# A change to a kernel

A Trainium2 kernel in raw Bass. Each change is traced through the code before it is run; then its result is given, and at the end why.

## The inputs

From the reference program:

~~~python
D_MODEL = 2048
BATCH = 1
SEQ = 256
DEPTH = 1
GRID_W = 64
CTX_LEN = 256
EPS = 1e-6
RWKV_HEADS = 16
RWKV_HEAD = 64
RWKV_DIM = RWKV_HEADS * RWKV_HEAD
DECAY_LORA = 96
AAA_LORA = 96
GATE_LORA = 256
N_DIR = 2
DECAY_SCALE = math.exp(-0.5)
LNX_EPS = 64e-5
MLA_HEADS = 16
Q_LORA = 512
KV_LORA = 512
QK_NOPE = 128
QK_ROPE = 64
V_HEAD = 128
ROPE_THETA = 10000.0
ATTN_SCALE = (QK_NOPE + QK_ROPE) ** -0.5
Q_BLOCK = 128
D_FF = 5632
CONV_W = 3
N_BRANCH = 2
RWKV_IN = 3 * RWKV_DIM + N_DIR * DECAY_LORA + N_DIR * AAA_LORA + GATE_LORA
MLA_IN = Q_LORA + KV_LORA + QK_ROPE
GATE_IN = N_BRANCH * D_MODEL
D_IN = RWKV_IN + MLA_IN + GATE_IN
RWKV_SPLITS = [RWKV_DIM, 2 * RWKV_DIM, 3 * RWKV_DIM,
               3 * RWKV_DIM + N_DIR * DECAY_LORA,
               3 * RWKV_DIM + N_DIR * (DECAY_LORA + AAA_LORA)]
DEPTH_2 = 2
D_POOL = D_MODEL // 2
D_ATTN = D_MODEL // 2
D_MIX = D_POOL + D_ATTN
POOL_WINDOWS = (2, 4, 8, 16)
N_POOL_GROUPS = len(POOL_WINDOWS)
O_POOL_V = 0
def setup_inputs(seed=0):
    out = dict(first_inputs(seed))
    for name, value in second_inputs(seed + 1).items():
        if name != "x":
            out[name + "_2"] = value
    return out
def setup_inputs(seed=0):
    import zlib
    import numpy as np
    out = dict(_drawn_inputs(seed))
    spreads = {}
    factors = {'norm_mix_pre': 4.66,
     'norm_mix_post': 8.0,
     'norm_ffn_pre': 6.715,
     'norm_ffn_post': 8.0,
     'rwkv_k_k': 46.211,
     'rwkv_k_a': 6.018,
     'rwkv_lnx_w': 38.494,
     'rwkv_lnx_b': 37.079,
     'mla_q_norm': 8.0,
     'mla_kv_norm': 8.0,
     'gate_b': 8.0,
     'ffn_conv_b': 8.0,
     'norm_w_2': 4.159,
     'pool_scale_2': 6.495,
     'q_norm_w_2': 8.0,
     'k_norm_w_2': 8.0,
     'lambda_q1_2': 3.711,
     'lambda_k1_2': 23.709,
     'lambda_k2_2': 7.969,
     'subln_w_2': 42.324}
    for name, (base, spread) in spreads.items():
        noise = np.random.default_rng([zlib.crc32(name.encode()), seed]).standard_normal(out[name].shape)
        drawn = base * np.exp(spread * noise) if base else spread * noise
        out[name] = __import__('jax').numpy.asarray(drawn.astype(out[name].dtype))
    for name, factor in factors.items():
        out[name] = (out[name] * factor).astype(out[name].dtype)
    return out
~~~

## The kernel

This version passes the check below. Parts that the changes do not touch are left out, as marked.

~~~python
from contextlib import ExitStack
import numpy as np
import concourse.bass as bass
from concourse import mybir
F32 = mybir.dt.float32
F32R = mybir.dt.float32r
ACT = mybir.ActivationFunctionType
ALU = mybir.AluOpType
AX = mybir.AxisListType
P = 128
D = 2048
DC = D // P
TOK = 256
T2 = 2 * TOK
N = 512
# ... lines 16 to 28 left out
RAW = 4
HL = 4
LA = 3
ADA_RAW = 3
ADA_HEAD = 8
HALF = D // 2
# ... lines 35 to 41 left out
def _bases():
# ... lines 43 to 46 left out
        c, b, d = c + n * nc_, b + n * nb, d + n * nd
# ... lines 48 to 58 stand in the diff
       ("subln", 2), ("lambda", 8)]
# ... lines 60 to 111 left out
    first = [masks[0], masks[0].T]
# ... lines 113 to 124 left out
    half, row = np.arange(P) // 64, np.arange(P) % 32
# ... lines 126 to 131 left out
def at(labels, label, it=0, base=0):
# ... lines 133 to 135 left out
        self.eng, self.sem, self.n = eng, sem, 0
    def then(self, ins):
        ins.then_inc(self.sem, 1)
        self.n += 1
        self.eng.wait_ge(self.sem, self.n)
def build(nc, A, out):
    ctx = ExitStack()
    with ctx:
        def sem(name):
            return ctx.enter_context(nc.semaphore(name))
        SBUF0 = 16512
        def sb(name, shape, kb, dt=F32):
            return nc.alloc_sbuf_tensor_at(name, shape, dt, offset=SBUF0 + int(kb * 1024))
        psum = ctx.enter_context(nc.psum_tensor("psum", [P, 8, 512], F32))
        PS = [psum[:, i, :] for i in range(8)]
        raw = sb("raw", [P, RAW, 2, N], 0)
        whi = sb("whi", [P, HL, N], 16, F32R)
        wlo = sb("wlo", [P, HL, N], 24, F32R)
        ada_raw = [sb(f"ada_raw{i}", [P, 2, N], kb) for i, kb in enumerate((32, 36, 60.5))]
        red_raw = [sb(f"red_raw{i}", [P, HALF], 32 + 4 * i) for i in range(2)]
# ... lines 156 to 167 left out
        smx = sb("smx", [P, 16], 69.375)
        spare = sb("spare", [P, 1], 69.625)
# ... lines 170 to 175 stand in the diff
        nap0 = sb("nap0", [P, 4, T2], 32)
        nacc0 = sb("nacc0", [P, T2], D0 + 134)
        ckvhi = sb("ckvhi", [P, 4, T2], D0 + 64, F32R)
        ckvlo = sb("ckvlo", [P, 4, T2], D0 + 72, F32R)
# ... lines 180 to 204 left out
        cond_l = sb("cond_l", [P, 2, D], D0 + 121.75)
        junk_l = sb("junk_l", [P, 2, HALF], D0 + 113.75)
        wl = sb("wl", [P, 2, T2], D0 + 64)
# ... lines 208 to 250 left out
        y_all = sb("y_all", [P, 9, TOK], D0 + 128)
        g_rwkv = sb("g_rwkv", [P, DC, TOK], D0 + 0)
# ... lines 253 to 264 stand in the diff
        nap3 = sb("nap3", [P, 4, TOK], D0 + 83)
        nsqw = sb("nsqw", [P, 2, 4, TOK], D0 + 105.75)
# ... lines 267 to 276 left out
        xall = sb("xall", [P, DC, T2], D0 + 104)
        nap6 = sb("nap6", [P, 4, T2], D0 + 64)
        nacc6 = sb("nacc6", [P, T2], D0 + 72)
        nsq6 = sb("nsq6", [P, 2, T2], D0 + 84)
        nrs6 = sb("nrs6", [P, T2], D0 + 80)
# ... lines 282 to 292 stand in the diff
# ... lines 293 to 298 left out
        stmp = sb("stmp", [P, 4, T2], 32)
        pw = sb("pw", [P, 4, 2, 256], D0 + 120)
        xp = sb("xp", [P, 4, 2, TOK + 32], D0 + 128)
# ... lines 302 to 305 left out
        def H(name, rows=slice(0, P)):
            return hcon[rows, HOFF[name]:HOFF[name] + dict(HEAD_CONST)[name]]
        def V(name, i=0, n=1):
            return vec[:, VOFF[name] + i:VOFF[name] + i + n]
        def Vd(name, i, n=1):
            return vec[:, bass.ds(VOFF[name] + i, n)]
# ... lines 312 to 320 left out
        blk_free = sem("blk_free")
# ... lines 322 to 328 left out
        red_in = [sem(f"red_in{i}") for i in range(2)]
        red_done = sem("red_done")
        cond_in = sem("cond_in")
# ... lines 332 to 337 stand in the diff
# ... lines 338 to 383 left out
# ... lines 384 to 389 stand in the diff
# ... lines 390 to 449 left out
        XT, CKV, CQ, WO, X1, YF, X2, X3 = range(8)
        Q0 = [0, 16, 20, 24, 31, 47, 54, 74, 90]
        M0 = [0, 1, 5, 9, 25, 41, 48, 80, 85]
# ... lines 453 to 458 left out
        cond_keep = nc.dram_tensor("cond_keep", (P, 2, D), F32, kind="Internal").ap()
# ... lines 460 to 462 left out
        def _(sp):
            def seg(view, c0, lc0, nch):
                for r in range(nch // 2):
                    lc = lc0 + 2 * r
                    src = view(r)
                    c = c0 + lc
                    if not isinstance(c, int) or c >= 2 * RAW:
                        sp.wait_ge(w_lo, c - 2 * RAW + 2)
                    slot = (lc // 2) % RAW
                    sp.dma_start(raw[:, slot, :, 0:src.shape[2]], src).then_inc(raw_in[slot], 16)
# ... lines 473 to 542 left out
            for k0, k1 in ((0, 4), (4, 8), (8, 12), (12, 13), (13, 14), (14, 15), (15, 16)):
                sp.wait_ge(blk_free, B0["out1"] + k1)
                sp.dma_start(out[:, k0:k1, :], xall[:, k0:k1, TOK:T2]).then_inc(out_st, 16)
            sp.wait_ge(out_st, 7 * 16)
        @block.gpsimd
# ... lines 548 to 558 stand in the diff
# ... lines 559 to 561 left out
                pool.dma_start(ada_raw[c % ADA_RAW][:, :, :], A[w][256 * kh:256 * kh + 256, bass.ds(col, N)].rearrange("(a p) n -> p a n", p=P)).then_inc(ada_in[c % ADA_RAW], 16)
# ... lines 563 to 600 left out
            def values_in(v0):
                pool.dma_start(v_t[:, :], rkv[bass.ds(v0, 1), :, :].rearrange("o p t -> p (o t)")).then_inc(v_in, 16)
# ... lines 603 to 647 left out
            pool.wait_ge(s_lo, 4)
# ... lines 649 to 665 stand in the diff
            pool.wait_ge(crow_in, 16)
            for l in range(2):
# ... lines 668 to 671 left out
                pool.dma_start(x2_keep[:, :, l * TOK:T2], xall[:, :, l * TOK:T2]).then_inc(x2_saved, 16)
                pool.wait_ge(x2_saved, 16 * l + 16)
# ... lines 674 to 679 stand in the diff
# ... lines 680 to 686 left out
        def _(pe):
# ... lines 688 to 705 left out
            def seg(c0, lc0, nch, b0, nblk, product, each=True, ready=None, between=None, parts=None, back=0):
                for k in range(nch):
                    slot = (lc0 + k) % HL
                    pe.wait_ge(w_lo, c0 + lc0 + k + 1)
                    if ready is not None:
                        pe.wait_ge(n_lo, ready + k + 1)
                    if parts and k % parts[1] == 0:
                        pe.wait_ge(s_lo, parts[0] + k // parts[1] + 1)
                    for m in range(nblk):
                        if k == 0 and callable(each):
# ... lines 716 to 724 stand in the diff
                    mm.then_inc(w_used, 1)
                    if between:
                        between(k)
# ... lines 728 to 738 stand in the diff
                if j == 0:
                    pe.wait_ge(n_std, R0[n])
                pe.matmul(PS[bank][:, 0:src.shape[-1]], ones, src, start=(j == 0), stop=(j == of - 1)).then_inc(n_mm, 1)
# ... lines 742 to 773 left out
            seg(C0["cq"], 0, 16, 0, 4, h1, each=False, between=key_steps)
            pe.wait_ge(n_lo, DC + 4)
# ... lines 776 to 786 stand in the diff
# ... lines 787 to 851 left out
            for it in range(1, 4):
                seg(C0["kv"] + it * 16, 0, 16, B0["kv"] + it * 4, 4, h2)
            for it in range(2):
# ... lines 855 to 861 stand in the diff
# ... lines 862 to 1131 left out
            def last_norm(k):
                if k == 0:
                    pe.wait_ge(rw_act, RW_ACT_END)
                    pe.matmul(PS[7][:, 0:TOK], bmean, yacc[:, :], start=True, stop=True).then_inc(rw_pe, 1)
# ... lines 1136 to 1156 stand in the diff
                total(X1, k, DC, nsq3[:, k % 2, :], 5, k + 1)
            f1 = rows(lambda k: fhi[:, k, :], lambda k: flo[:, k, :], TOK)
# ... lines 1159 to 1188 left out
            for l in range(2):
                if l == 1:
                    pe.wait_ge(n_add, DC - 1 + 11)
# ... lines 1192 to 1205 stand in the diff
# ... lines 1206 to 1308 left out
# ... lines 1309 to 1315 stand in the diff
        def _(act):
            own = Own(act, act_own)
            def hi(c0, lcs, width=N):
                for lc in lcs:
                    c = c0 + lc
                    if lc % 2 == 0:
                        act.wait_ge(raw_in[(lc // 2) % RAW], 2 * c0 + 16 * (lc // 8 + 1))
                    if not isinstance(c, int) or c >= HL:
                        act.wait_ge(w_used, c - HL + 1)
                    act.activation(whi[:, lc % HL, 0:width], raw[:, (lc // 2) % RAW, lc % 2, 0:width], ACT.Copy).then_inc(w_hi, 1)
# ... lines 1326 to 1328 left out
            def block_done(c_end, d0, m, nblk):
                if m < nblk - 1:
                    act.wait_ge(blk_done, d0 + m + 1)
                else:
                    act.wait_ge(w_used, c_end)
# ... lines 1334 to 1552 left out
            for it in range(8):
# ... lines 1554 to 1626 left out
                done(act.activation(yacc[:, :].rearrange("p (b e c) -> p b e c", e=2, c=CH), psum[:, 2:4, 0:P].rearrange("p e (b c) -> p b e c", c=CH), ACT.Copy), "yc")
                dve_at("Z16")
# ... lines 1629 to 1634 stand in the diff
                    if half == 0 and it == 0:
# ... lines 1636 to 1640 left out
                        for g in range(4):
                            split_hi(y_all[:, 1:9, :], yhi, g, 2)
# ... lines 1643 to 1665 stand in the diff
                    act.wait_ge(n_mm, M0[WO] + 4 * g - 4)
                act.activation(nsqw[:, g % 2, :, :], wo[:, 4 * g:4 * g + 4, :], ACT.Square).then_inc(n_sq, 1)
            for it in range(4):
                c = C0["wout"] + it * 16
                if it == 0:
# ... lines 1671 to 1674 left out
                    act.wait_ge(s_lo, 4 + 8 + 4)
                else:
                    hi(c, range(LA, 8))
# ... lines 1678 to 1690 stand in the diff
# ... lines 1691 to 1756 left out
            for l in range(2):
# ... lines 1758 to 1762 left out
                T = T2 if l == 0 else TOK
# ... lines 1764 to 1767 left out
                for it in range(2):
                    c = C0[f"poolv{l}"] + it * 16
                    hi(c, range(LA if it else LA + 14, 16 + LA))
                    for m in range(4):
# ... lines 1772 to 1774 left out
# ... lines 1775 to 1781 stand in the diff
                    c, d0, b = C0[f"qkv{'ab'[it]}{l}"], D1[f"qkv{'ab'[it]}{l}"], B0[f"qkv{'ab'[it]}{l}"]
                    def squares(ns):
                        for n in ns:
                            ts = slice(t0 if n < 4 else 0, T2)
# ... lines 1786 to 1789 left out
                    for i in range(3):
# ... lines 1791 to 1794 left out
                        else:
# ... lines 1796 to 1803 left out
# ... lines 1804 to 1813 stand in the diff
# ... lines 1814 to 1839 left out
                def gates(name, it):
                    for k in range(32):
# ... lines 1842 to 1846 left out
                        if it == 1 and k == 31:
                            act.wait_ge(at_dve[l], 2 * len(AT_DVE[l]))
                            act.activation(mixhi0[:, :, t0:T2], mix[:, 0:2, t0:T2], ACT.Copy).then_inc(s_hi, 1)
                        for m in range(4 if k % 16 == 15 else 0):
                            n = 16 * l + 8 * it + 4 * j + m
# ... lines 1852 to 1858 stand in the diff
# ... lines 1859 to 1884 left out
        def _(dve):
            own = Own(dve, dve_own)
            def lo(c0, lcs, width=N):
                for lc in lcs:
                    dve.wait_ge(w_hi, c0 + lc + 1)
                    dve.tensor_tensor(wlo[:, lc % HL, 0:width], raw[:, (lc // 2) % RAW, lc % 2, 0:width],
                                      whi[:, lc % HL, 0:width].bitcast(F32), ALU.subtract).then_inc(w_lo, 1)
            def reduced(n, cond, junk, acc=None):
                m, j = n // 2, n % 2
                dve.wait_ge(red_in[m % 2], 16 * (m // 2) + 16)
                if n >= 2:
# ... lines 1896 to 1901 stand in the diff
# ... lines 1902 to 1904 left out
                dst = mod[:, n:n + 4, :].rearrange("p (h m) j -> p h m j", m=2)
# ... lines 1906 to 2053 left out
            def r_shift(it, m):
                if m == 0:
                    dve.wait_ge(sh_free, it + 5)
# ... lines 2057 to 2068 stand in the diff
            for it in range(4):
# ... lines 2070 to 2108 left out
            TT, TS, STT = dve.tensor_tensor, dve.tensor_scalar, dve.scalar_tensor_tensor
# ... lines 2110 to 2289 left out
            TT, TS, STT = dve.tensor_tensor, dve.tensor_scalar, dve.scalar_tensor_tensor
            ns = [0]
            def split_lo(src, hi_, lo_, g, n=4):
# ... lines 2293 to 2295 left out
                TT(lo_[:, s, :], src[:, s, :], hi_[:, s, :].bitcast(F32), ALU.subtract).then_inc(s_lo, 1)
            def block_done(c_end, d0, m, nblk):
                if m < nblk - 1:
# ... lines 2299 to 2315 stand in the diff
                    lo(c, range(LA + 4 * j, LA + 4 * j + 4))
                    split_lo(oT, ohi, olo, (2 * it + j + 6) % 8, 2)
# ... lines 2318 to 2326 stand in the diff
                lo(c, range(LA, 8))
                if it:
# ... lines 2329 to 2337 stand in the diff
                        own.then(t)
                t.then_inc(mg_done, 1)
            lo(C0["wout"], (3, 4, 5))
# ... lines 2341 to 2351 stand in the diff
# ... lines 2352 to 2415 left out
            for n in range(4):
                lo(C0["ffn1"], range(4 * n + LA, 4 * n + 2 + LA))
                if n:
                    dve.wait_ge(n_sq, Q0[YF] + n)
                    own.then(TT(nsqy[:, n - 1, 0:2, :], nsqy[:, n - 1, 0:2, :], nsqy[:, n - 1, 2:4, :], ALU.add))
                    TT(nsqy[:, n - 1, 0, :], nsqy[:, n - 1, 0, :], nsqy[:, n - 1, 1, :], ALU.add).then_inc(yf_add, 1)
                lo(C0["ffn1"], range(4 * n + 2 + LA, 4 * n + 4 + LA))
# ... lines 2423 to 2430 stand in the diff
# ... lines 2431 to 2442 left out
                T = T2 if l == 0 else TOK
# ... lines 2444 to 2450 left out
                def window(it, m):
# ... lines 2452 to 2463 left out
                    if it == 1 and m < 2:
# ... lines 2465 to 2470 stand in the diff
                        k = it * 4 + g * 2 + j
                        TS(mix[:, k, t0:T2], PS[5 + j][:, 0:T], V("pool_scale", 8 * l + k), None, ALU.mult).then_inc(pm_done, 1)
# ... lines 2473 to 2477 left out
# ... lines 2478 to 2483 stand in the diff
                        for b in bs:
                            g = V("qn_2" if b < 4 else "kn_2", l)
                            dve.wait_ge(at_act[l], at(AT_ACT[l], f"sq{b}", it))
                            dve.wait_ge(at_pe[l], at(AT_PE[l], f"r{b // 2}", it))
# ... lines 2488 to 2512 stand in the diff
# ... lines 2513 to 2515 left out
                def attention(it, k):
# ... lines 2517 to 2544 left out
                    if k == SPREAD_AT[l]:
                        for h in range(4):
                            n = it * 4 + 8 + h
                            dve.wait_ge(at_pe[l], at(AT_PE[l], f"co{h}", it))
                            done(STT(mix[:, n, t0:T2], mix[:, n, t0:T2], sub2[:, l:l + 1], PS[4 + h][:, t0:T2], ALU.mult, ALU.mult), f"fo{h}", it)
                def gates(name, it):
# ... lines 2551 to 2556 stand in the diff
                        if l == 1:
                            attention(it, k)
# ... lines 2559 to 2564 stand in the diff
                            ns[0] += 1
                            dve.wait_ge(s_hi, ns[0])
# ... lines 2567 to 2575 stand in the diff
# ... lines 2576 to 2578 left out
                def out_add(it, ahead):
# ... lines 2580 to 2590 left out
                    for m in range(4):
                        block_done(c + 16, D1[f"out{l}"] + it * 3, m, 4)
                        n = bass.ds(it * 4 + m, 1)
# ... lines 2594 to 2600 stand in the diff
# ... lines 2601 to 2631 left out
    cond = np.tile(np.stack([x["c_2"].reshape(D), x["c_ctx_2"].reshape(D)])[None], (P, 1, 1))
# ... lines 2633 to 2650 left out
    A = {k: nc.dram_tensor(f"in_{k}", a.shape, F32, kind="ExternalInput").ap() for k, a in arrays.items()}
# ... lines 2652 to 2655 left out
~~~

## The check

Each version is built for the chip and then run in the instruction-level simulator with its race detector on. The run must end, and the outputs must be finite and agree with the reference within bounds. A version can fail by a data race, a semaphore race, a deadlock, NaN or inf, wrong values, a read of memory that it has not written, or a refusal by the build. The simulator fills memory that was never written with NaN and refuses most reads of bytes that still belong to an earlier tile.

## Change 1, to the kernel above

~~~diff
--- before.py
+++ after.py
@@ -48,11 +48,13 @@
     return chunk, block, done
 C0, B0, D1 = _bases()
 RED_FIRST = 8
-RED_KV0, RED_KV, RED_R, RED_GL, RED_GATE, RED_WOUT = 0, 16, 3, 0, 7, 8
+RED_KV0, RED_KV, RED_R, RED_GL, RED_GATE, RED_WOUT = 0, 16, 3, 0, 5, 5
 RED_EARLY = RED_KV0 + 3 * RED_KV + 2 * RED_R + RED_KV + RED_GL
 RED_MID = RED_EARLY + 7 * RED_GATE + 4 * RED_WOUT
 RED_ALL = 256
-RED_FFN = [11 if i < RED_ALL - RED_MID - 100 else 10 for i in range(10)]
+RED_VALUES, RED_HEADS = 8, (8, 18, 10)
+RED_LATE = RED_ALL - RED_VALUES - sum(RED_HEADS)
+RED_FFN = [(RED_LATE - RED_MID) * (i + 1) // 10 - (RED_LATE - RED_MID) * i // 10 for i in range(10)]
 VEC = [("b_ada", 96), ("mix_pre", 16), ("mix_post", 16), ("ffn_pre", 16), ("ffn_post", 16), ("gate_b", 32),
        ("conv_w0", 44), ("conv_w1", 44), ("conv_w2", 44), ("conv_b", 44), ("q_norm", 4), ("kv_norm", 4),
        ("mu", 30), ("b_ada_2", 96), ("norm_2", 32), ("pool_scale", 16), ("qn_2", 2), ("kn_2", 2),
@@ -170,6 +172,7 @@
         D0 = 70
         hhi = sb("hhi", [P, 2, DC, TOK], D0 + 0, F32R)
         hlo = sb("hlo", [P, 2, DC, TOK], D0 + 32, F32R)
+        h_two = sb("h_two", [P, 2, 2, DC, TOK], D0 + 0, F32R)
         xT = sb("xT", [P, DC, T2], D0 + 96)
         nsq0 = sb("nsq0", [P, 2, T2], D0 + 128)
         nrs0 = sb("nrs0", [P, T2], D0 + 132)
@@ -253,12 +256,16 @@
         g_mla = sb("g_mla", [P, DC, TOK], D0 + 32)
         yhi = sb("yhi", [P, 8, TOK], D0 + 64, F32R)
         ylo = sb("ylo", [P, 8, TOK], D0 + 72, F32R)
+        y_two = sb("y_two", [P, 2, 8, TOK], D0 + 64, F32R)
         ohi = sb("ohi", [P, DC, TOK], D0 + 16, F32R)
         olo = sb("olo", [P, DC, TOK], D0 + 48, F32R)
+        o_two = sb("o_two", [P, 2, 2, DC, TOK], D0 + 16, F32R)
         mrg = sb("mrg", [P, DC, TOK], D0 + 105.75)
         mhi = sb("mhi", [P, DC, TOK], D0 + 0, F32R)
         mlo = sb("mlo", [P, DC, TOK], D0 + 32, F32R)
+        m_two = sb("m_two", [P, 2, 2, DC, TOK], D0 + 0, F32R)
         wo = sb("wo", [P, DC, TOK], D0 + 64)
+        o_sum = sb("o_sum", [P, 4, TOK], D0 + 64)
         cf = sb("cf", [P, DC], 69.4375)
         nsq3 = sb("nsq3", [P, 2, TOK], D0 + 80)
         nrs3 = sb("nrs3", [P, TOK], D0 + 82)
@@ -282,11 +289,16 @@
         mix = sb("mix", [P, DC, T2], D0 + 64)
         mixhi = sb("mixhi", [P, DC, T2], D0 + 0, F32R)
         mixlo = sb("mixlo", [P, DC, T2], D0 + 32, F32R)
+        mix_two = sb("mix_two", [P, 2, DC, T2], D0 + 0, F32R)
         qk = sb("qk", [P, 8, T2], D0 + 96)
         mixhi0 = sb("mixhi0", [P, 2, T2], D0 + 96, F32R)
         mixlo0 = sb("mixlo0", [P, 2, T2], D0 + 100, F32R)
+        mix0_two = sb("mix0_two", [P, 2, 2, T2], D0 + 96, F32R)
         v2 = sb("v2", [P, 4, N], D0 + 112)
         pr = sb("pr", [P, 3, 2, T2], D0 + 120)
+        red_tail = [sb(f"red_tail{i}", [P, HALF], D0 + 112 + 4 * i) for i in range(2)]
+        cond_t = sb("cond_t", [P, 2, D], D0 + 80)
+        junk_t = sb("junk_t", [P, HALF], 60.5)
         aTs = sb("aTs", [P, 2, 4, P], D0 + 132)
         sq2 = sb("sq2", [P, 4, T2], D0 + 120)
         rope2 = sb("rope2", [P, 2, TOK], D0 + 128)
@@ -332,6 +344,7 @@
         cond_ready = sem("cond_ready")
         cond_st = sem("cond_st")
         cond_in2 = sem("cond_in2")
+        cond_in3 = sem("cond_in3")
         sc_ready = sem("sc_ready")
         n_sq = sem("n_sq")
         n_mm = sem("n_mm")
@@ -384,6 +397,9 @@
         LAST_PE, LAST_ACT, LAST_DVE = ["mn", "vr"], ["sd"], ["ce", "out"]
         RW_END = len(FIRST_DVE) + 8 * len(RW_DVE) + len(LAST_DVE)
         SCAN = [[0, 1, 2, 3, 4, 5, 6, 7], [3, 2, 1, 0, 7, 6, 5, 4]]
+        low_out = sem("low_out")
+        silu = sem("silu")
+        gate_sg = sem("gate_sg")
         s_hi = sem("s_hi")
         s_lo = sem("s_lo")
         mg_done = sem("mg_done")
@@ -548,11 +564,11 @@
         def _(pool):
             for i in range(4):
                 pool.dma_start(xT[:, 4 * i:4 * i + 4, :], A["xT"][:, 4 * i:4 * i + 4, :]).then_inc(xT_in[i], 16)
-            def reduce_in(n0, n1):
+            def reduce_in(n0, n1, bufs=red_raw):
                 for m in range(n0 // 2, n1 // 2):
                     if m >= 2:
                         pool.wait_ge(red_done, 2 * m - 2)
-                    pool.dma_start(red_raw[m % 2][:, :], A["w_adaT"][m // 2 * P:m // 2 * P + P, m % 2 * HALF:m % 2 * HALF + HALF]).then_inc(red_in[m % 2], 16)
+                    pool.dma_start(bufs[m % 2][:, :], A["w_adaT"][m // 2 * P:m // 2 * P + P, m % 2 * HALF:m % 2 * HALF + HALF]).then_inc(red_in[m % 2], 16)
             def ada_half(w, col, it, j, kh):
                 c = 8 * j + kh
                 if not isinstance(it, int) or it > 0 or c >= ADA_RAW:
@@ -649,17 +665,17 @@
             pool.dma_start(cond_l[:, :, :], cond_keep).then_inc(cond_in2, 16)
             pool.wait_ge(ada_used, 8 * (ADA_HEAD + 24))
             pool.wait_ge(w_used, C0["gate"] + 8)
-            reduce_in(RED_EARLY, RED_EARLY + 4 + 2 * RED_GATE)
+            reduce_in(RED_EARLY, RED_EARLY + 14)
             pool.wait_ge(cond_in2, 16)
             pool.dma_start(oT[:, :, :], o_keep).then_inc(o_in, 16)
-            reduce_in(RED_EARLY + 4 + 2 * RED_GATE, RED_EARLY + 7 * RED_GATE + 4)
+            reduce_in(RED_EARLY + 14, RED_EARLY + 38)
             pool.wait_ge(o_in, 16)
             pool.wait_ge(s_lo, 4 + 8)
             pool.dma_start(x1[:, :, :], A["xT"][:, :, TOK:T2]).then_inc(x1_in, 16)
             pool.wait_ge(x1_in, 16)
-            reduce_in(RED_EARLY + 7 * RED_GATE + 4, RED_ALL)
+            reduce_in(RED_EARLY + 38, RED_LATE)
             pool.wait_ge(u_lo, 44)
-            pool.wait_ge(red_done, RED_ALL)
+            pool.wait_ge(red_done, RED_LATE)
             pool.dma_start(xall[:, :, 0:TOK], A["ctx_2T"]).then_inc(crow_in, 16)
             pool.dma_start(hcon[:, :], A["hconsts"]).then_inc(hcon_in, 16)
             pool.wait_ge(hcon_in, 16)
@@ -674,6 +690,10 @@
                 pool.wait_ge(n_lo, (3 + l) * DC + 8)
                 pool.dma_start(pw[:, :, :, :], A["pool_w"][l].rearrange("g (k p) n -> p g k n", p=P)).then_inc(pw_in, 16)
                 pool.wait_ge(pw_in, 16 * l + 16)
+                if l == 0:
+                    pool.dma_start(cond_t[:, :, :], cond_keep).then_inc(cond_in3, 16)
+                    reduce_in(RED_LATE, RED_ALL, red_tail)
+                    pool.wait_ge(cond_in3, 16)
                 pool.wait_ge(at_dve[l], 2 * len(AT_DVE[l]))
                 if l == 0:
                     pool.dma_start(xall[:, :, :], x2_keep).then_inc(x2_in, 16)
@@ -716,9 +736,9 @@
                             each(m)
                         elif k == 0 and each:
                             pe.wait_ge(blk_free, b0 + m - 3 - back)
-                        pairs, dst, first = product(m, k, slot)
-                        for i, (l, r) in enumerate(pairs):
-                            mm = pe.matmul(dst, l, r, start=(k == 0 and i == 0 and first), stop=(k == nch - 1 and i == 2),
+                        pairs, first = product(m, k, slot)
+                        for i, (dst, l, r) in enumerate(pairs):
+                            mm = pe.matmul(dst, l, r, start=(k == 0 and i == 0 and first), stop=(k == nch - 1 and i == len(pairs) - 1),
                                            skip_group_check=True)
                         if k == nch - 1 and m < nblk - 1:
                             mm.then_inc(blk_done, 1)
@@ -728,11 +748,19 @@
             def rows(xhi, xlo, T, bank=0):
                 def product(m, k, slot):
                     wh, wl = whi[:, slot, m * P:m * P + P], wlo[:, slot, m * P:m * P + P]
-                    return [(wh, xhi(k)), (wh, xlo(k)), (wl, xhi(k))], PS[bank + m][:, 0:T], True
+                    dst = PS[bank + m][:, 0:T]
+                    return [(dst, wh, xhi(k)), (dst, wh, xlo(k)), (dst, wl, xhi(k))], True
+                return product
+            def halves(x, bank=0):
+                def product(m, k, slot):
+                    wh, wl = whi[:, slot, m * P:m * P + P], wlo[:, slot, m * P:m * P + P]
+                    dst = PS[bank + m][:, :]
+                    return [(dst.rearrange("p (s t) -> p s t", t=TOK), wh, x(k)), (dst[:, 0:TOK], wl, x(k)[:, 0, :])], True
                 return product
             h2 = rows(lambda k: hhi[:, :, k, :], lambda k: hlo[:, :, k, :], T2)
             h1 = rows(lambda k: hhi[:, 1, k, :], lambda k: hlo[:, 1, k, :], TOK)
-            h1_far = rows(lambda k: hhi[:, 1, k, :], lambda k: hlo[:, 1, k, :], TOK, bank=4)
+            h1_near = halves(lambda k: h_two[:, :, 1, k, :])
+            h1_far = halves(lambda k: h_two[:, :, 1, k, :], bank=4)
             def total(n, j, of, src, bank=5, squares=None):
                 if squares:
                     pe.wait_ge(n_sq, Q0[n] + squares)
@@ -776,11 +804,13 @@
             def ukv(m, k, slot):
                 if m < 2:
                     wh, wl = whi[:, slot, m * P:m * P + P], wlo[:, slot, m * P:m * P + P]
-                    return [(wh, ckvhi[:, k, :]), (wh, ckvlo[:, k, :]), (wl, ckvhi[:, k, :])], PS[m][:, :], True
+                    dst = PS[m][:, :]
+                    return [(dst, wh, ckvhi[:, k, :]), (dst, wh, ckvlo[:, k, :]), (dst, wl, ckvhi[:, k, :])], True
                 t = m - 2
                 wh, wl = whi[:, slot, 256:512], wlo[:, slot, 256:512]
                 xh, xl = ckvhi[:, k, t * P:t * P + P], ckvlo[:, k, t * P:t * P + P]
-                return [(xh, wh), (xh, wl), (xl, wh)], PS[2 + t // 2][:, (t % 2) * 256:(t % 2) * 256 + 256], t % 2 == 0
+                dst = PS[2 + t // 2][:, (t % 2) * 256:(t % 2) * 256 + 256]
+                return [(dst, xh, wh), (dst, xh, wl), (dst, xl, wh)], t % 2 == 0
             def scores(a, u):
                 h, q0 = u // 2, (u % 2) * P
                 if u == 0:
@@ -855,7 +885,8 @@
                 seg(C0["r"] + it * 16, 0, 16, B0["r"] + it * 4, 4, h1)
             def lora(m, k, slot):
                 wh, wl_ = whi[:, slot, m * LORA:m * LORA + P], wlo[:, slot, m * LORA:m * LORA + P]
-                return [(wh, hhi[:, :, k, :]), (wh, hlo[:, :, k, :]), (wl_, hhi[:, :, k, :])], PS[m][:, :], True
+                dst = PS[m][:, :]
+                return [(dst, wh, hhi[:, :, k, :]), (dst, wh, hlo[:, :, k, :]), (dst, wl_, hhi[:, :, k, :])], True
             seg(C0["lora"], 0, 16, B0["lora"], 4, lora)
             seg(C0["gl"], 0, 16, B0["gl"], 2, h1)
             pe.wait_ge(blk_free, B0["gate"])
@@ -1136,21 +1167,21 @@
                 if k == 2:
                     pe.wait_ge(rw_dve, at(LAST_DVE, "ce", 0, RW_DVE_END))
                     pe.matmul(PS[7][:, 0:TOK], bmean, fin[:, 1, :], start=True, stop=True).then_inc(rw_pe, 1)
-            seg(C0["gate"], 0, 16, B0["gate"], 4, h1, each=gate_free, between=last_norm)
+            seg(C0["gate"], 0, 16, B0["gate"], 4, h1_near, each=gate_free, between=last_norm)
             for it in range(1, 8):
                 if it == 1:
                     pe.wait_ge(rw_dve, RW_END)
                     pe.wait_ge(rw_act, RW_ACT_END + 1)
-                seg(C0["gate"] + it * 16, 0, 16, B0["gate"] + it * 4, 4, h1_far if it % 2 else h1, back=4)
-            for name, n, xh, xl, split in (("rproj", 8, yhi, ylo, (0, 2)), ("mproj", 16, ohi, olo, (4 + 7, 16))):
+                seg(C0["gate"] + it * 16, 0, 16, B0["gate"] + it * 4, 4, h1_far if it % 2 else h1_near, back=4)
+            for name, n, x2, split in (("rproj", 8, y_two, (0, 2)), ("mproj", 16, o_two[:, :, 0, :, :], (4 + 7, 16))):
                 for it in range(4):
-                    x_ = rows(lambda k: xh[:, k, :], lambda k: xl[:, k, :], TOK, bank=it % 2 * 4)
+                    x_ = halves(lambda k: x2[:, :, k, :], bank=it % 2 * 4)
                     seg(C0[name] + it * n, 0, n, B0[name] + it * 4, 4, x_, parts=split, back=4)
             def out_steps(g):
                 for m in range(4):
                     total(WO, 4 * g + m, DC, nsqw[:, g % 2, m, :], 5, g + 1 if g < 3 else 4 + m)
             for it in range(4):
-                seg(C0["wout"] + it * 16, 0, 16, B0["wout"] + it * 4, 4, rows(lambda k: mhi[:, k, :], lambda k: mlo[:, k, :], TOK), parts=(4 + 8, 4),
+                seg(C0["wout"] + it * 16, 0, 16, B0["wout"] + it * 4, 4, halves(lambda k: m_two[:, :, 0, k, :]), parts=(4 + 8, 4),
                     between=lambda k: k == 12 and it > 0 and out_steps(it - 1))
             out_steps(3)
             for k in range(DC):
@@ -1192,14 +1223,15 @@
                     total(X3, 0, 5, nacc6[:, :])
                     for q in range(4):
                         total(X3, q + 1, 5, nsq6[:, q % 2, :], 5, 13 + q)
-                hl = h2 if l == 0 else h1
+                hl = h2 if l == 0 else h1_near
                 T = T2 if l == 0 else TOK
                 t0 = T2 - T
                 if l == 0:
                     pe.wait_ge(dn_free, 176)
                 def v_rows(m, k, slot):
                     xh, xl = hhi[:, m // 2, k, (m % 2) * P:(m % 2) * P + P], hlo[:, m // 2, k, (m % 2) * P:(m % 2) * P + P]
-                    return [(xh, whi[:, slot, :]), (xh, wlo[:, slot, :]), (xl, whi[:, slot, :])], PS[m][:, :], True
+                    dst = PS[m][:, :]
+                    return [(dst, xh, whi[:, slot, :]), (dst, xh, wlo[:, slot, :]), (dst, xl, whi[:, slot, :])], True
                 units = UNITS[l]
                 def pooled(it, k):
                     if k not in (7, 13):
@@ -1309,7 +1341,10 @@
                 heads(1)
                 gates("attng", 1)
                 pe.wait_ge(at_dve[l], 2 * len(AT_DVE[l]))
-                xm = rows(lambda k: (mixhi0 if k < 2 else mixhi)[:, k, t0:T2], lambda k: (mixlo0 if k < 2 else mixlo)[:, k, t0:T2], T)
+                if l == 0:
+                    xm = rows(lambda k: (mixhi0 if k < 2 else mixhi)[:, k, :], lambda k: (mixlo0 if k < 2 else mixlo)[:, k, :], T2)
+                else:
+                    xm = halves(lambda k: (mix0_two if k < 2 else mix_two)[:, :, k, TOK:T2])
                 for it in range(4):
                     seg(C0[f"out{l}"] + it * 16, 0, 16, B0[f"out{l}"] + it * 4, 4, xm, parts=(16 + 8 * l, 2))
         @block.scalar
@@ -1629,6 +1664,13 @@
                 chunk_decays(done)
             def split_hi(src, dst, g, n=4):
                 act.activation(dst[:, n * g:n * g + n, :], src[:, n * g:n * g + n, :], ACT.Copy).then_inc(s_hi, 1)
+            def low_half(dst, bank):
+                act.activation(dst, PS[bank][:, TOK:T2], ACT.Copy).then_inc(low_out, 1)
+            def gate_values(n):
+                for m in range(4 * n, 4 * n + 4):
+                    act.wait_ge(blk_free, B0["gate"] + m + 1)
+                    dst = (g_rwkv, g_mla)[m // 16][:, m % 16, :]
+                    act.activation(dst, dst, ACT.Sigmoid, bias=V("gate_b", m)).then_inc(gate_sg, 1)
             for half, dst in enumerate((g_rwkv, g_mla)):
                 for it in range(4):
                     c, d0 = C0["gate"] + half * 64 + it * 16, D1["gate"] + half * 12 + it * 3
@@ -1643,23 +1685,33 @@
                             hi(c, (8 + 2 * g, 9 + 2 * g))
                         hi(c, range(16, 16 + LA))
                     else:
-                        hi(c, range(LA, 16 + LA))
+                        hi(c, range(LA, LA + 2))
+                        gate_values(4 * half + it - 1)
+                        hi(c, range(LA + 2, 16 + LA))
                     for m in range(4):
                         block_done(c + 16, d0, m, 4)
-                        act.activation(dst[:, bass.ds(it * 4 + m, 1), :], PS[it % 2 * 4 + m][:, 0:TOK].unsqueeze(1), ACT.Sigmoid,
-                                       bias=Vd("gate_b", it * 4 + 16 * half + m)).then_inc(blk_free, 1)
+                        low_half(dst[:, it * 4 + m, :], it % 2 * 4 + m)
+            gate_values(7)
             act.wait_ge(w_used, C0["rproj"])
             act.wait_ge(o_in, 16)
             for it in range(4):
                 for j in range(2):
                     hi(C0["rproj"] + it * 8, range(LA + 4 * j, LA + 4 * j + 4))
                     split_hi(oT, ohi, (2 * it + j + 6) % 8, 2)
+                for m in range(4):
+                    block_done(C0["rproj"] + it * 8 + 8, D1["rproj"] + it * 3, m, 4)
+                    low_half(mrg[:, it * 4 + m, :], it % 2 * 4 + m)
             for it in range(4):
                 hi(C0["mproj"] + it * 16, range(LA, 8))
                 if it:
                     act.wait_ge(mg_done, it)
                     split_hi(mrg, mhi, it - 1)
                 hi(C0["mproj"] + it * 16, range(8, 16 + LA))
+                for m in range(4):
+                    block_done(C0["mproj"] + it * 16 + 16, D1["mproj"] + it * 3, m, 4)
+                    if it:
+                        act.wait_ge(blk_free, B0["mproj"] + it * 4 - 3 + m)
+                    low_half(o_sum[:, m, :], it % 2 * 4 + m)
             def out_squares(g):
                 act.wait_ge(blk_free, B0["wout"] + 4 * g + 4)
                 if g >= 2:
@@ -1678,13 +1730,12 @@
                     out_squares(it - 1)
                 hi(c, range(8, 16 + LA))
                 for m in range(4):
-                    if it == 3 and m == 0:
-                        act.wait_ge(n_mm, M0[WO] + 8)
                     block_done(c + 16, D1["wout"] + it * 3, m, 4)
-                    if it < 3:
-                        act.activation(wo[:, 4 * it + m, :], PS[m][:, 0:TOK], ACT.Copy).then_inc(blk_free, 1)
-                    else:
-                        act.activation(nsqw[:, 1, m, :], PS[m][:, 0:TOK], ACT.Square).then_inc(n_sq, 1)
+                    low_half(wo[:, 4 * it + m, :], m)
+            act.wait_ge(n_mm, M0[WO] + 8)
+            for m in range(4):
+                act.wait_ge(blk_free, B0["wout"] + 12 + m + 1)
+                act.activation(nsqw[:, 1, m, :], wo[:, 12 + m, :], ACT.Square).then_inc(n_sq, 1)
             act.activation(spare[:, :], C("one"), ACT.Sqrt)
             root(WO, nrs3[:, :], 5, D)
             for k in range(DC):
@@ -1775,7 +1826,7 @@
                         if l == 0:
                             act.activation(xp[:, m, :, 16:16 + TOK], PS[m][:, :].rearrange("p (s t) -> p s t", t=TOK), ACT.Copy).then_inc(blk_free, 1)
                         else:
-                            act.activation(xp[:, m, 1, 16:16 + TOK], PS[m][:, 0:TOK], ACT.Copy).then_inc(blk_free, 1)
+                            low_half(xp[:, m, 1, 16:16 + TOK], m)
                 def done(ins):
                     ins.then_inc(at_act[l], 1)
                 def heads(it):
@@ -1804,10 +1855,14 @@
                             act.wait_ge(at_pe[l], at(AT_PE[l], "n7", it))
                             done(act.activation(rs2[:, :], PS[5][:, :], ACT.Sqrt, bias=C("eps", 0, 1), scale=1.0 / 64))
                             hi(c, range(48, 48 + LA))
+                        if l == 0 and it == 0 and i == 2:
+                            act.wait_ge(red_done, RED_ALL)
                         for m in range(4):
                             block_done(c + 16 * i + 16, d0 + 3 * i, m, 4)
-                            ts = slice(t0 if i == 0 else 0, T2)
-                            dst = qk[:, 4 * i + m, ts] if i < 2 else v2[:, m, :]
+                            if l and i == 0:
+                                low_half(qk[:, m, TOK:T2], m)
+                                continue
+                            dst = qk[:, 4 * i + m, :] if i < 2 else v2[:, m, :]
                             act.activation(dst, PS[m][:, 0:dst.shape[1]], ACT.Copy).then_inc(blk_free, 1)
                         if l == 0 and it == 0 and i == 0:
                             act.wait_ge(lam_mm, 1)
@@ -1852,7 +1907,13 @@
                             block_done(c + 16, D1[f"{name}{l}"] + 3 * j, m, 4)
                             if n >= 4:
                                 act.wait_ge(sg_done, n - 3)
-                            act.activation(stmp[:, m, 0:T], PS[m][:, 0:T], ACT.Silu).then_inc(blk_free, 1)
+                            if l == 0:
+                                act.activation(stmp[:, m, 0:T], PS[m][:, 0:T], ACT.Silu).then_inc(blk_free, 1)
+                            else:
+                                low_half(stmp[:, m, 0:T], m)
+                        for m in range(4 if l and k % 16 == 15 else 0):
+                            act.wait_ge(blk_free, B0[f"{name}1"] + 4 * j + m + 1)
+                            act.activation(stmp[:, m, 0:T], stmp[:, m, 0:T], ACT.Silu).then_inc(silu, 1)
                         if l == 0 or k % 16 == 15:
                             turned(it, k)
                         attention(it, k)
@@ -1896,6 +1957,11 @@
                     dve.wait_ge(red_done, n - 1)
                 b = m // 2 + 32
                 acc = mod2[:, b, j:j + 1] if acc is None else acc[:, j:j + 1]
+                if n >= RED_LATE:
+                    dve.wait_ge(red_done, n)
+                    dve.tensor_tensor_reduce(junk[:, :], red_tail[m % 2][:, :], cond[:, j, m % 2 * HALF:m % 2 * HALF + HALF], 1.0,
+                                             acc if m % 2 else V("b_ada_2", b), ALU.mult, ALU.add, acc).then_inc(red_done, 1)
+                    return
                 dve.tensor_tensor_reduce(junk[:, n % 2, :], red_raw[m % 2][:, :], cond[:, j, m % 2 * HALF:m % 2 * HALF + HALF], 1.0,
                                          acc if m % 2 else V("b_ada_2", b), ALU.mult, ALU.add, acc).then_inc(red_done, 1)
             def ada_bias(g, mod, bias, n, cond):
@@ -2057,12 +2123,12 @@
                 shift(m, it * 4 + m, (B0["r"] + it * 4 + m + 1, it * 4 + 16 + m + 1), sh_out[:, m, 0:TOK].unsqueeze(1), True)
             def lora_shift(m):
                 shift(m, 24 + m, (B0["lora"] + m + 1, 24 + m + 1), both((wl if m < 2 else al)[:, m % 2, :]))
-            def lo_reduced(c, cond, junk, n, skip=0, width=N, after=N, shifts=None):
+            def lo_reduced(c, cond, junk, n, skip=0, width=N, after=N, shifts=None, early=16):
                 for i in range(skip, 16):
                     lo(c, (LA + i,), after if LA + i >= 16 else width)
                     if shifts and i % 2 == 1 and i < 8:
                         shifts(i // 2)
-                    for _ in range((i - skip + 1) * n // (16 - skip) - (i - skip) * n // (16 - skip)):
+                    for _ in range((i - skip + 1) * n // (early - skip) - (i - skip) * n // (early - skip) if i < early else 0):
                         reduced(lo_reduced.n, cond, junk)
                         lo_reduced.n += 1
             lo_reduced.n = 0
@@ -2299,17 +2365,26 @@
                     dve.wait_ge(blk_done, d0 + m + 1)
                 else:
                     dve.wait_ge(w_used, c_end)
+            low_n = [0]
+            def add_halves(dst, bank):
+                low_n[0] += 1
+                dve.wait_ge(low_out, low_n[0])
+                return TT(dst, dst, PS[bank][:, 0:TOK], ALU.add)
             lo(C0["gate"], (7,))
             for g in range(4):
                 split_lo(y_all[:, 1:9, :], yhi, ylo, g, 2)
                 lo(C0["gate"], (8 + 2 * g, 9 + 2 * g))
             lo(C0["gate"], range(16, 16 + LA))
-            for it in range(1, 8):
+            for it in range(8):
+                c = C0["gate"] + it * 16
                 if it == 1:
-                    lo(C0["gate"] + 16, range(LA, LA + 5))
+                    lo(c, range(LA, LA + 5))
                     dve.wait_ge(cond_in2, 16)
-                lo_reduced(C0["gate"] + it * 16, cond_l, junk_l, RED_GATE, 5 if it == 1 else 0)
-            dve.wait_ge(blk_free, B0["rproj"])
+                if it:
+                    lo_reduced(c, cond_l, junk_l, RED_GATE, 5 if it == 1 else 0, early=12)
+                for m in range(4):
+                    add_halves((g_rwkv, g_mla)[it // 4][:, it % 4 * 4 + m, :], it % 2 * 4 + m).then_inc(blk_free, 1)
+            dve.wait_ge(gate_sg, 32)
             for it in range(4):
                 c = C0["rproj"] + it * 8
                 for j in range(2):
@@ -2318,9 +2393,9 @@
                 if it == 0:
                     dve.wait_ge(s_lo, ns[0])
                 for m in range(4):
-                    block_done(c + 8, D1["rproj"] + it * 3, m, 4)
-                    n = bass.ds(it * 4 + m, 1)
-                    TT(mrg[:, n, :], PS[it % 2 * 4 + m][:, 0:TOK].unsqueeze(1), g_rwkv[:, n, :], ALU.mult).then_inc(blk_free, 1)
+                    n = it * 4 + m
+                    own.then(add_halves(mrg[:, n, :], it % 2 * 4 + m))
+                    TT(mrg[:, n, :], mrg[:, n, :], g_rwkv[:, n, :], ALU.mult).then_inc(blk_free, 1)
             dve.wait_ge(blk_free, B0["mproj"])
             for it in range(4):
                 c = C0["mproj"] + it * 16
@@ -2329,9 +2404,9 @@
                     split_lo(mrg, mhi, mlo, it - 1)
                 lo(c, range(8, 16 + LA))
                 for m in range(4):
-                    block_done(c + 16, D1["mproj"] + it * 3, m, 4)
-                    n = bass.ds(it * 4 + m, 1)
-                    TT(g_mla[:, n, :], PS[it % 2 * 4 + m][:, 0:TOK].unsqueeze(1), g_mla[:, n, :], ALU.mult).then_inc(blk_free, 1)
+                    n = it * 4 + m
+                    own.then(add_halves(o_sum[:, m, :], it % 2 * 4 + m))
+                    TT(g_mla[:, n, :], o_sum[:, m, :], g_mla[:, n, :], ALU.mult).then_inc(blk_free, 1)
                     dve.wait_ge(blk_free, B0["mproj"] + it * 4 + m + 1)
                     t = TT(mrg[:, n, :], mrg[:, n, :], g_mla[:, n, :], ALU.add)
                     if m < 3:
@@ -2341,11 +2416,10 @@
             split_lo(mrg, mhi, mlo, 3)
             dve.wait_ge(s_lo, ns[0])
             for it in range(4):
-                lo_reduced(C0["wout"] + it * 16, cond_l, junk_l, RED_WOUT, 0 if it else 3)
+                lo_reduced(C0["wout"] + it * 16, cond_l, junk_l, RED_WOUT, 0 if it else 3, early=12)
+                for m in range(4):
+                    add_halves(wo[:, 4 * it + m, :], m).then_inc(blk_free, 1)
             assert lo_reduced.n == RED_MID
-            for m in range(4):
-                dve.wait_ge(n_sq, Q0[WO] + 4 + m)
-                TS(wo[:, 12 + m, :], PS[m][:, 0:TOK], 1.0, None, ALU.mult).then_inc(blk_free, 1)
             dve.wait_ge(blk_free, B0["wout"] + 16)
             def residual(n, dst, src, g0, post, ready):
                 own.then(TT(cf[:, :], mod1[:, g0:g0 + 16, 0], V(post, 0, 16), ALU.mult))
@@ -2423,8 +2497,10 @@
                 add_up(C0["ffn1"], 0, D1["ffn1"], n)
             dve.wait_ge(dn_free, 176)
             residual(YF, lambda k: xall[:, k, TOK:T2], yffn, 80, "ffn_post", None)
-            dve.wait_ge(red_done, RED_ALL)
+            dve.wait_ge(red_done, RED_LATE)
             for l in range(2):
+                if l == 1:
+                    dve.wait_ge(red_done, RED_ALL)
                 gains(mod2, 48 * l + 16, V("norm_2", 16 * l, 16))
                 if l == 0:
                     norm_scale(X2, nrs6[:, 0:TOK])
@@ -2465,6 +2541,9 @@
                         dve.wait_ge(pw_mm, 4 * l + 2)
                     TT(pl[:, m, 0:T].rearrange("p (s t) -> p s t", t=TOK), sw[:, 1 - cur, sq_, 16:16 + TOK], x_[:, :, 16:16 + TOK], ALU.subtract).then_inc(pl_done, 1)
                     dve.wait_ge(pl_done, n + 1)
+                def values_in(it):
+                    for m in range(4):
+                        add_halves(xp[:, m, 1, 16:16 + TOK], m).then_inc(blk_free, 1)
                 def pooled(it, g):
                     dve.wait_ge(pw_mm, 4 * l + it * 2 + g + 1)
                     for j in range(2):
@@ -2478,6 +2557,10 @@
                 def done(ins, label, it):
                     ins.then_inc(at_dve[l], 1)
                     dve.wait_ge(at_dve[l], at(AT_DVE[l], label, it))
+                def late(n):
+                    for _ in range(n):
+                        reduced(lo_reduced.n, cond_t, junk_t)
+                        lo_reduced.n += 1
                 def heads(it):
                     c = C0[f"qkv{'ab'[it]}{l}"]
                     def ropes(bs):
@@ -2488,25 +2571,33 @@
                             own.then(STT(rope2[:, 0, :], qk[:, b, TOK:T2], g, cos, ALU.mult, ALU.mult))
                             own.then(TT(rope2[:, 1, :], PS[(4, 6, 7, 4)[b // 2]][:, b % 2 * TOK:b % 2 * TOK + TOK], sin, ALU.mult))
                             done(TT(qk[:, b, TOK:T2], rope2[:, 0, :], rope2[:, 1, :], ALU.add), f"t{b}", it)
+                    tails = RED_HEADS if l == 0 and it == 0 else (0, 0, 0)
                     for i in range(16):
                         lo(c, (LA + i,))
                         if it == 0:
                             pool_steps(1, i)
+                        late((i + 1) * tails[0] // 16 - i * tails[0] // 16)
                     if it == 0:
                         for i in range(2):
                             t = TS(rotw[:, i, :], rot, V(("qn_2", "kn_2")[i], l), None, ALU.mult)
                         t.then_inc(rotw_ok, 1)
+                    for m in range(4 if l else 0):
+                        add_halves(qk[:, m, TOK:T2], m).then_inc(blk_free, 1)
                     if l:
                         done(dve.memset(sq2[:, :, 0:TOK], 0.0), "z", it)
-                    lo(c, range(16 + LA, 32 + LA))
+                    for i in range(16):
+                        lo(c, (16 + LA + i,))
+                        late((i + 1) * tails[1] // 16 - i * tails[1] // 16)
                     if l == 0 and it == 0:
                         dve.wait_ge(lam_e, 1)
                         for i in range(2):
                             own.then(TT(lam[:, 4 + i:5 + i], lam[:, 2 * i:2 * i + 1], lam[:, 2 * i + 1:2 * i + 2], ALU.subtract))
                             own.then(TS(lam[:, 4 + i:5 + i], lam[:, 4 + i:5 + i], LAM_INIT[i], None, ALU.add))
-                    lo(c, range(32 + LA, 41))
-                    ropes((0, 1, 2))
-                    lo(c, range(41, 45))
+                    for i in range(32 + LA, 45):
+                        lo(c, (i,))
+                        late(tails[2] // 10)
+                        if i == 40:
+                            ropes((0, 1, 2))
                     ropes((3, 4, 5))
                     lo(c, range(45, 48))
                     ropes((6, 7))
@@ -2551,6 +2642,8 @@
                     def gated(j):
                         for m in range(4):
                             dve.wait_ge(blk_free, B0[f"{name}{l}"] + j * 4 + m + 1)
+                            if l:
+                                dve.wait_ge(silu, it * 8 + j * 4 + m + 1)
                             n = it * 8 + j * 4 + m
                             TT(mix[:, n, t0:T2], mix[:, n, t0:T2], stmp[:, m, 0:T], ALU.mult).then_inc(sg_done, 1)
                     for k in range(32):
@@ -2559,6 +2652,8 @@
                         lo(C0[f"{name}{l}"] + 16 * (k // 16), (LA + k % 16,))
                         if l == 0:
                             attention(it, k)
+                        for m in range(4 if l and k % 16 == 15 else 0):
+                            add_halves(stmp[:, m, 0:T], m).then_inc(blk_free, 1)
                         if k == 17:
                             gated(0)
                         if it == 1 and k == 31:
@@ -2567,9 +2662,17 @@
                             TT(mixlo0[:, :, t0:T2], mix[:, 0:2, t0:T2], mixhi0[:, :, t0:T2].bitcast(F32), ALU.subtract).then_inc(s_lo, 1)
                     gated(1)
                 lo(C0[f"poolv{l}"], range(LA + 14, 16 + LA))
+                if l:
+                    values_in(0)
                 for i in range(16):
                     lo(C0[f"poolv{l}"] + 16, (LA + i,))
                     pool_steps(0, i)
+                    if l == 0 and i == 8:
+                        dve.wait_ge(cond_in3, 16)
+                    if l == 0 and i >= 8:
+                        late(RED_VALUES // 8)
+                if l:
+                    values_in(1)
                 heads(0)
                 dve.wait_ge(pm_done, 8 * l + 8)
                 gates("poolg", 0)
@@ -2594,7 +2697,9 @@
                         gate = lambda j: mod2[:, bass.ds(it * 4 + 48 * l + 32 + m, 1), j:j + 1].rearrange("p a b -> p (a b)")
                         if l == 0:
                             own.then(STT(xall[:, n, 0:TOK], PS[m][:, 0:TOK].unsqueeze(1), gate(1), xall[:, n, 0:TOK], ALU.mult, ALU.add))
-                        STT(xall[:, n, TOK:T2], PS[m][:, T - TOK:T].unsqueeze(1), gate(0), xall[:, n, TOK:T2], ALU.mult, ALU.add).then_inc(blk_free, 1)
+                        else:
+                            own.then(STT(xall[:, n, TOK:T2], PS[m][:, 0:TOK].unsqueeze(1), gate(0), xall[:, n, TOK:T2], ALU.mult, ALU.add))
+                        STT(xall[:, n, TOK:T2], PS[m][:, TOK:T2].unsqueeze(1), gate(0), xall[:, n, TOK:T2], ALU.mult, ALU.add).then_inc(blk_free, 1)
                 if l == 0:
                     for it in range(4):
                         out_add(it, LA)
~~~

### Trace

1. Hunks in order.
   - Reduction counts: RED_GATE and RED_WOUT become 5; RED_VALUES, RED_HEADS and RED_LATE are new.
   - Joint views `h_two`, `y_two`, `o_two`, `m_two`, `mix_two`, `mix0_two`; buffers `o_sum`, `red_tail`, `cond_t`, `junk_t`; semaphores `cond_in3`, `low_out`, `silu`, `gate_sg`.
   - Pool: new split of `reduce_in`, plus late loads after `pw_in`.
   - PE: each pair carries its own dst; `halves` issues two matmuls (512 and 256 columns) for gate, rproj, mproj, wout and the l = 1 segments that take `hl` or `xm`.
   - ACT: `low_half` copies bank columns 256:512 to SBUF; sigmoid, silu and square move after the sum.
   - DVE: `add_halves` adds columns 0:256; late reductions; `out_add` for l = 1 adds both halves.

2. Views. `h_two` has stride 2·16·1 KiB = 32 KiB between s = 0 and 1: hhi at D0+0, hlo at D0+32. `y_two` has stride 8 KiB: 64 and 72. `o_two` starts at 16 with stride 32: 16 and 48. `m_two` gives 0 and 32, `mix_two` 0 and 32, `mix0_two` 96 and 100. All match their parts.

3. `halves` arithmetic. The first matmul puts wh·xh in columns 0:256 and wh·xl in 256:512; the second adds wl·xh to 0:256. Only k = 0, i = 0 has `start`, over the full 512 columns, so the smaller matmul accumulates on set bits. The sum of the halves is the old three products. 512 fp32 columns are one bank, which is legal.

4. Reduction counts. RED_EARLY = 48+6+16 = 70. RED_MID = 70+35+20 = 125. RED_LATE = 256−8−36 = 212. FFN shares sum to 87. Late: 8 in values, then 8, 18, and one for each of chunks 35..44 = 10; total 44, ending at 256. Pool brings n = 70..83, 84..107, 108..211. Gate reductions reach 105 before rproj, so the load for m = 53, which waits `red_done` 104, cannot block x1. The counts close.

5. Late buffers. `red_tail` at 112..120 lies on xall chunks 4..7, and `cond_t` at 80..96 on nrs6 and nsq6. Does the norm still read them? Pool waited `n_lo` ≥ 3·16+8 = 56. Earlier norms give 16+4+4+16 = 40, so 56 is the whole l = 0 norm; x2_keep was also saved, under `x2_saved`. `v2` reuses 112..120 only after ACT's `wait_ge(red_done, RED_ALL)` at i = 2. Mix chunks 8..15 follow in attention. Neighbours of `junk_t` near 60.5 are partly left out; `ada_raw[2]` already used those 4 KiB.

6. Gate handoff. For it = 0, m = 0: ACT reads PS[0][256:512] and raises `low_out` to 1; DVE waits 1, reads PS[0][0:256] and raises `blk_free`; `gate_values(0)` waits `B0+1`. ACT has moved to bank 1, so the two readers do not share a bank. For it = 1 the banks are 4..7. The last one, `gate_values(7)`, waits for 32, and DVE then waits `gate_sg` 32. No cycle: DVE's adds precede that wait.

7. `o_sum` at 64..68 covers yhi. The ACT write in mproj it = 0 follows PE's mproj blocks, which follow all rproj matmuls; the page on TensorE states that matmuls complete in program order. For it = 1, m = 0 ACT waits `B0+1`, raised by DVE's read of `o_sum[0]`. The wout write of `wo` follows PE products that need the split of mrg group 3, itself after the last `o_sum` read. Ordered.

8. mrg in rproj has changed writer. Formerly DVE alone wrote it first, after `if it == 0: dve.wait_ge(s_lo, ns[0])`. Now ACT writes first with `low_half(mrg[:, it * 4 + m, :], ...)`. What did that DVE wait protect? Its old consumer reads PS and g_rwkv and writes mrg; no split result is read. Together with the order `(2 * it + j + 6) % 8`, which takes oT groups 6, 7 first, it points to mrg chunk 0 (from D0+105.75) lying on the end of oT, chunk 15. The declaration of oT is left out, so this placement is an inference. It is coherent: `junk_l` at 113.75 is live while oT is loaded, so oT must end by there, and mproj waits for all eight splits, so the rotated order has no product to serve.

9. Is ACT ordered behind DVE's split reads? DVE at it = 0 runs lo of chunks 3..6, split_lo group 6, lo of chunks 7..10, split_lo group 7. ACT runs hi 3..6, split_hi 6, hi 7..10, split_hi 7, then `block_done`. The PE segment has n = 8; its last k waits `w_lo` for chunk 7. That lo stands after split_lo 6 on DVE but before split_lo 7. So `blk_done` and `w_used` can arrive while DVE has not read oT chunks 14, 15.

10. Could another ACT wait close it? hi for chunk 10 needs `w_used` through chunk 6. Raw data for chunks 10, 11 needs `w_lo` through chunk 3. `o_in` comes from the load. rproj parts wait only for `s_lo` up to 4, the y splits. mrg[:, 0] over chunk 15, in group 7, is not ordered through chunk 7. ACT's write at m = 0 has no edge from DVE's split_lo 7. The old DVE `s_lo` wait now stands before `add_halves`, too late for ACT's write.

11. mrg chunks 8..15 also cover `junk_l` (113.75..121.75). Those DVE writes precede the gate `blk_free` increments on DVE's strict FIFO, and ACT waited for all 32 of them in `gate_values`. The wout reductions write `junk_l` after `wait_ge(s_lo, ns[0])`. Closed.

12. wout and l = 1. For it = 3 ACT waits `M0[WO]+8` before `nsqw[:, 1]` and `blk_free` before each square. DVE's order of `low_out` uses matches ACT's: 32, 16, 16, 16, then poolv, qkv and gates. `silu` reaches 8 per it, as DVE expects with `it * 8 + j * 4 + m + 1`. `out_add` for l = 1 adds 0:TOK under `own.then`, then TOK:T2. For l = 0 the old slice T−TOK:T equals TOK:T2. Parts of attention are left out.

13. Weighing. The masks, counts and sums close. The one open access is ACT's early write of mrg chunk 0 while DVE may still read the second oT group. It rests on the inferred overlap, but a retained guard and the rotated order both indicate it. If present, nothing orders the pair, and the forecast is a data race in rproj it = 0. Values would often still be right in timing, which leaves the race detector to report it.

Verdict before the run: it fails with a data race (chance of passing: 36 in 100).

### Result

The version read memory that it had not written, or went out of bounds.

~~~text
RuntimeError: Attempt to read data for sbuf tensor h_two_73 (id: 30) accessed memory that's potentially conflicting with
  - hhi_71 (line 150, 
~~~

## Trying a fix

The message says that a read through `h_two_73` (id 30) met bytes conflicting with `hhi_71`; "line 150" belongs to `hhi_71` and is likely the allocation in `sb`, and the rest is cut. The splits write `hhi` and `hlo`, while `h1_near` reads `h_two[:, :, 1, k, :]`. The offsets agree, as step 2 found, but `h_two` is a separate allocation that nothing writes. The change set this off, and repeated it with `y_two`, `o_two`, `m_two`, `mix_two` and `mix0_two`. Each pair needs one tensor, with its two names as slices, so writer and reader share ownership. Changing only the reader would lose the joint matmul. The patch also restores on ACT the order of steps 8 to 10: 4 y splits and 2 oT splits give `s_lo` 6 before the first `mrg` write.

~~~diff
--- before.py
+++ after.py
@@ -171,7 +171,7 @@
         spare = sb("spare", [P, 1], 69.625)
         D0 = 70
-        hhi = sb("hhi", [P, 2, DC, TOK], D0 + 0, F32R)
-        hlo = sb("hlo", [P, 2, DC, TOK], D0 + 32, F32R)
         h_two = sb("h_two", [P, 2, 2, DC, TOK], D0 + 0, F32R)
+        hhi = h_two[:, 0, :, :, :]
+        hlo = h_two[:, 1, :, :, :]
         xT = sb("xT", [P, DC, T2], D0 + 96)
         nsq0 = sb("nsq0", [P, 2, T2], D0 + 128)
@@ -255,14 +255,14 @@
         g_rwkv = sb("g_rwkv", [P, DC, TOK], D0 + 0)
         g_mla = sb("g_mla", [P, DC, TOK], D0 + 32)
-        yhi = sb("yhi", [P, 8, TOK], D0 + 64, F32R)
-        ylo = sb("ylo", [P, 8, TOK], D0 + 72, F32R)
         y_two = sb("y_two", [P, 2, 8, TOK], D0 + 64, F32R)
-        ohi = sb("ohi", [P, DC, TOK], D0 + 16, F32R)
-        olo = sb("olo", [P, DC, TOK], D0 + 48, F32R)
+        yhi = y_two[:, 0, :, :]
+        ylo = y_two[:, 1, :, :]
         o_two = sb("o_two", [P, 2, 2, DC, TOK], D0 + 16, F32R)
+        ohi = o_two[:, 0, 0, :, :]
+        olo = o_two[:, 1, 0, :, :]
         mrg = sb("mrg", [P, DC, TOK], D0 + 105.75)
-        mhi = sb("mhi", [P, DC, TOK], D0 + 0, F32R)
-        mlo = sb("mlo", [P, DC, TOK], D0 + 32, F32R)
         m_two = sb("m_two", [P, 2, 2, DC, TOK], D0 + 0, F32R)
+        mhi = m_two[:, 0, 0, :, :]
+        mlo = m_two[:, 1, 0, :, :]
         wo = sb("wo", [P, DC, TOK], D0 + 64)
         o_sum = sb("o_sum", [P, 4, TOK], D0 + 64)
@@ -288,11 +288,11 @@
         nrs6 = sb("nrs6", [P, T2], D0 + 80)
         mix = sb("mix", [P, DC, T2], D0 + 64)
-        mixhi = sb("mixhi", [P, DC, T2], D0 + 0, F32R)
-        mixlo = sb("mixlo", [P, DC, T2], D0 + 32, F32R)
         mix_two = sb("mix_two", [P, 2, DC, T2], D0 + 0, F32R)
+        mixhi = mix_two[:, 0, :, :]
+        mixlo = mix_two[:, 1, :, :]
         qk = sb("qk", [P, 8, T2], D0 + 96)
-        mixhi0 = sb("mixhi0", [P, 2, T2], D0 + 96, F32R)
-        mixlo0 = sb("mixlo0", [P, 2, T2], D0 + 100, F32R)
         mix0_two = sb("mix0_two", [P, 2, 2, T2], D0 + 96, F32R)
+        mixhi0 = mix0_two[:, 0, :, :]
+        mixlo0 = mix0_two[:, 1, :, :]
         v2 = sb("v2", [P, 4, N], D0 + 112)
         pr = sb("pr", [P, 3, 2, T2], D0 + 120)
@@ -1701,4 +1701,6 @@
                 for m in range(4):
                     block_done(C0["rproj"] + it * 8 + 8, D1["rproj"] + it * 3, m, 4)
+                    if it == 0 and m == 0:
+                        act.wait_ge(s_lo, 6)
                     low_half(mrg[:, it * 4 + m, :], it % 2 * 4 + m)
             for it in range(4):
~~~

Every high and low part now belongs to the tensor that the joint matmul reads, at unchanged addresses. The wait for 6 cannot block: DVE reaches that split from work ACT has already issued. Risks are that the ownership check spans the gap between two halves, where `g_mla` lies inside the span of `h_two`, that a left-out line uses a name as a tensor handle, or that a later race was hidden. The first matters most, yet a passing outcome seems slightly likelier. Chance of passing: 54 in 100.

The patched version passed the check.

The run confirms that slices of one tensor satisfy the check; it was not run on a chip. Those slices leave addresses and instructions as they were, so that part only quiets the check. The wait for `s_lo` 6 is the one added order. It holds ACT's first `mrg` write until DVE's split. No run tested it alone, and the place of `oT` rests on left-out lines.

## Why change 1 failed

The deciding rule is the check's stated refusal of bytes that still belong to an earlier tile, applied per tensor and not per address. Before the change each half was written and read under its own name, so the rule had nothing to refuse. Of the joint views, `h_two` is the first that the printed code reads, likely in the first matmul of the gate segment; the reads of the other five come later and were not reached.

Addresses do not change with the repair, so the slices satisfy the checker and cure nothing on silicon. By the code's offsets, a chip would read the same intended bytes: for this fault only the checker objects.

The trace in hindsight. Step 2 stopped short. Its "All match their parts." is true of addresses and strides, but it took equal addresses for a legal read. It never asked who writes `h_two` under that name. The printed code answers: an allocation, two lambdas that read, and no write. The gate segment also comes before rproj, so the alias is met first even if the race exists. Step 13's "The one open access" is therefore false, and its forecast of a data race names the wrong failure for this run.

The race of steps 8 to 10 would be a second fault, and the failing version stopped before reaching it. The arithmetic of steps 9 and 10 holds: split groups 6 and 7 are `oT` chunks 12 to 15, and the last k of the first rproj segment needs only weight chunk 7. The patched version orders the pair with a wait for `s_lo` 6 before the first `low_half` into `mrg`. Its pass does not show that the wait was needed: the placement of `oT` stays unprinted, and no run shows the race.

To carry over. When a change adds a second tensor over bytes that other names write, in order to read two of them with one access pattern, check that the bytes are written under the new name or that the old names are slices of it; matching offsets do not satisfy this simulator.
